# A change to a kernel

A Trainium2 kernel in Tile. Each change is traced through the code before it is run; then its result is given, and at the end why.

## The inputs

From the reference program:

~~~python
D_MODEL = 1024
BATCH = 1
SEQ = 512
DEPTH = 2
CHUNK = 64
EPS = 1e-6
ROPE_THETA = 10000.0
N_BRANCH = 3
GM_GROUPS = 4
GM_GROUP_DIM = 128
GM_WIDTH = GM_GROUPS * GM_GROUP_DIM
GM_BLOCK = 128
ATT_HEADS = 4
ATT_HEAD_DIM = 128
ATT_WIDTH = ATT_HEADS * ATT_HEAD_DIM
IDX_HEADS = 8
IDX_DIM = 64
TOPK_MAX = 256
Q_BLOCK = 128
LRU_BLOCKS = 8
LRU_BLOCK_DIM = 64
LRU_WIDTH = LRU_BLOCKS * LRU_BLOCK_DIM
LRU_CONV = 4
LRU_C = 8.0
FFN_DIM = 2816
FFN_CONV = 3
IN_SIZES = (GM_WIDTH, GM_WIDTH, ATT_WIDTH, ATT_WIDTH, ATT_WIDTH,
            IDX_HEADS * IDX_DIM, IDX_DIM, IDX_HEADS, LRU_WIDTH, LRU_WIDTH)
IN_SPLITS = tuple(int(v) for v in np.cumsum(IN_SIZES)[:-1])
D_IN = int(sum(IN_SIZES))
BRANCH_WIDTH = 512
kernel_name = 'hybrid_gmlp_dsa_rglru_convffn_block'
_first_inputs = setup_inputs
_narrow_inputs = setup_inputs
~~~

The reference program's inputs, by name, type and shape:

~~~text
x: float32 [1, 512, 1024]
c: float32 [1, 1024]
w_mod: float32 [2, 1024, 6144]
b_mod: float32 [2, 6144]
g_pre1: float32 [2, 1024]
g_post1: float32 [2, 1024]
w_in: float32 [2, 1024, 4168]
gm_v_g: float32 [2, 512]
gm_w_s: float32 [2, 4, 128, 128]
gm_b_s: float32 [2, 4, 128]
lru_conv_w: float32 [2, 4, 512]
lru_conv_b: float32 [2, 512]
lru_w_r: float32 [2, 8, 64, 64]
lru_b_r: float32 [2, 512]
lru_w_i: float32 [2, 8, 64, 64]
lru_b_i: float32 [2, 512]
lru_lam: float32 [2, 512]
w_branch: float32 [2, 3, 512, 1024]
w_gate: float32 [2, 1024, 3072]
b_gate: float32 [2, 3072]
w_o: float32 [2, 1024, 1024]
g_pre2: float32 [2, 1024]
g_post2: float32 [2, 1024]
ffn_w_up: float32 [2, 1024, 5632]
ffn_conv_w: float32 [2, 3, 5632]
ffn_conv_b: float32 [2, 5632]
ffn_w_down: float32 [2, 2816, 1024]
~~~

## The kernel

This version passes the check below. Parts that the changes do not touch are left out, as marked.

~~~python
from contextlib import ExitStack
import numpy as np
import concourse.bass as bass
import concourse.tile as tile
from concourse import mybir
from concourse._compat import with_exitstack
F32 = mybir.dt.float32
F32R = mybir.dt.float32r
I32 = mybir.dt.int32
AF = mybir.ActivationFunctionType
ALU = mybir.AluOpType
AX = mybir.AxisListType
P = 128
D = 1024
KT = D // P
SEQ = 512
TB = SEQ // P
DEPTH = 2
FFN = 2816
FT = FFN // P
EPS = 1e-6
NEG = -1.0e30
TOPK = 128
C_Q, C_K, C_V, C_QI, C_KI, C_WI, C_LX, C_LG = 1024, 1536, 2048, 2560, 3072, 3136, 3144, 3656
O_CW, O_CB, O_BR, O_BI, O_LAM, O_GV, O_BG, O_FW, O_FB, O_WI, O_SH = (
    0, 16, 20, 24, 28, 32, 36, 60, 192, 236, 300)
NCOL = 316
# ... lines 28 to 35 stand in the diff
        for p in range(4):
            r += [("gate", b, 2 * p), ("gate", b, 2 * p + 1), ("br", b, p)]
        return r
    n += branch(2)
    n += [("v", t) for t in range(4)]
    for j in range(4):
        n += [("k", j), ("q", j)]
    n += branch(0) + branch(1)
    n += [("wo", k) for k in range(KT)]
    for j in range(FT):
        n += [("up", j), ("up", FT + j)]
    n += [("dn", k) for k in range(FT)]
    return n
UNITS = unit_names()
NU = len(UNITS)
@with_exitstack
def trunk_kernel(ctx: ExitStack, tc: tile.TileContext, x, cc, wm, wu, cp, rows, gmw, gmb, lruw, cst, out):
    nc = tc.nc
# ... lines 54 to 61 stand in the diff
    pp = ctx.enter_context(tc.tile_pool(name="pp", bufs=8, space=bass.MemoryType.PSUM))
    dp = ctx.enter_context(tc.tile_pool(name="dp", bufs=1, space=bass.MemoryType.DRAM))
    ctx.enter_context(tc.manual_schedule())
    V, A_, G_, T_ = nc.vector, nc.scalar, nc.gpsimd, nc.tensor
    cnt = [0]
    def nm(s):
        cnt[0] += 1
        return f"{s}_{cnt[0]}"
    def S(dt=F32, shape=None):
        return sp.tile(shape or [P, 512], dt, tag="S", name=nm("s"), bufs=NS)
    def small(w=8, dt=F32):
        return sp.tile([P, w], dt, tag="sm", name=nm("sm"), bufs=40)
    def bank(shape=None):
        return pp.tile(shape or [P, 512], F32, tag="ps", name=nm("ps"))
    def act(o, i, f, bias=0.0, scale=1.0, acc=None):
        if acc is None:
            A_.activation(o, i, f, bias=bias, scale=scale)
        else:
            A_.activation(o, i, f, bias=bias, scale=scale, accum_out=acc)
    def copy(o, i, scale=1.0):
        A_.activation(o, i, AF.Copy, scale=scale)
    def tt(o, a, b, op, eng=None):
        (eng or V).tensor_tensor(o, a, b, op)
    def ts(o, a, s1, s2, op0, op1=None, eng=None):
        if op1 is None:
            (eng or V).tensor_scalar(o, a, s1, None, op0=op0)
        else:
            (eng or V).tensor_scalar(o, a, s1, s2, op0=op0, op1=op1)
    def stt(o, a, s, b, op0, op1):
        V.scalar_tensor_tensor(o, a, s, b, op0=op0, op1=op1)
# ... lines 92 to 101 stand in the diff
            self.nd = 0
            self.ncv = 0
            self.hold = None
            self.st = {}
# ... lines 106 to 112 stand in the diff
                self.nd += 1
        def conv(self, upto):
            lim = (self.cur if self.hold is None else self.hold) + RB
            while self.ncv < min(upto, lim, DEPTH * NU):
                self.dma(self.ncv + 1)
                t = self.st.pop(self.ncv)
                h = wp.tile([P, 1024], F32R, tag="wh", name=nm("wh"), bufs=RB)
# ... lines 120 to 126 stand in the diff
            assert UNITS[self.cur % NU][0] == kind, (UNITS[self.cur % NU], kind)
            self.conv(self.cur + 1 + LA)
            w = self.w.pop(self.cur)
            self.cur += 1
            return w
    W = Stream()
    class Bg:
# ... lines 134 to 141 stand in the diff
                while budget > 0 and t[1] <= self.slot:
                    try:
                        c = next(t[0])
                    except StopIteration:
                        self.tasks.remove(t)
                        break
                    if c < 0:
                        t[1] = self.slot - c
                    else:
                        budget -= c
        def drain(self):
            for t in self.tasks:
                for _ in t[0]:
                    pass
            self.tasks = []
        def finish(self, gen):
            for t in list(self.tasks):
                if t[0] is gen:
                    for _ in gen:
# ... lines 161 to 184 stand in the diff
    cos_i, sin_i = ks[:, K_CI:K_CI + 512], ks[:, K_SI:K_SI + 512]
    craw = one.tile([P, KT], F32, name="craw")
# ... lines 187 to 192 stand in the diff
    G_.memset(bias0, 0.0)
    G_.memset(bias0[0:64, 64:128], NEG)
    xd = dp.tile([TB, P, D], F32, name="xd")
    mod = {}
# ... lines 197 to 238 stand in the diff
        hT[0] = one.tile([P, KT, 512], F32R, tag="hh", name=nm("hh"))
        hT[1] = one.tile([P, KT, 512], F32R, tag="hl", name=nm("hl"))
    def sumsq(srcs):
        s = small(2)
# ... lines 243 to 254 stand in the diff
            sl = slice(hf * 512, (hf + 1) * 512)
            stt(t, xs[hf], y, mod["A", s][:, sl], M, M)
            tt(t, t, mod["B", s][:, sl], AD, G_)
            xa.append(t)
        return xa
    def norm_out(tb, xa):
        for hf in range(2):
            p = bank([P, 4, P])
            for i in range(4):
                T_.transpose(p[:, i, :], xa[hf][:, i * P:(i + 1) * P], ident)
            oh = hT[0][:, hf * 4:hf * 4 + 4, tb * P:(tb + 1) * P]
# ... lines 266 to 277 stand in the diff
        for _ in range(n):
            w = W.get(kind)
            p = bank()
            cm(p, w, 0, 256)
            us.append((w, p))
        return us
    def finish_halves(us):
        for w, p in us:
            cm(p, w, 256, 256)
            carry.append(p)
    def col(kind, budget=2.0):
        if carry:
            p = carry.pop(0)
            return p
        p = bank()
        w = W.get(kind)
        cm(p, w)
        return p
# ... lines 296 to 356 stand in the diff
        copy(r[64:128], p[0:64])
        d = S()
        tt(d, p, cs, M)
        tt(r, r, sn, M, G_)
        tt(d, d, r, AD, G_)
        return d
    def indexer(qi, kih, wi, res):
        for i in (3, 2, 1):
            n = P * (i + 1)
            acc = S()
            for h in range(8):
                p = bank()
                mm(p[:, :n], qi[h // 2][:, i * P:(i + 1) * P], kih[h % 2][:, :n], True, True)
                if h == 0:
                    r = acc
# ... lines 372 to 387 left out
            cur = sc
            for it in range(TOPK // 8):
                m = m8[:, it * 8:it * 8 + 8]
                V.max(m, cur[:, :n])
                if it < TOPK // 8 - 1:
                    V.match_replace(wk[:, :n], m, cur[:, :n], -3.0e38)
                cur = wk
                yield 1.2 * n / 512
            t = m8[:, TOPK - 1:TOPK]
            need = small(1)
            V.tensor_scalar(junk2[:, :TOPK], m8, t, None, op0=ALU.is_equal, op1=AD, accum_out=need)
            eq = S()
            gt = S()
            ts(eq[:, :n], sc[:, :n], t, None, ALU.is_equal)
            ts(gt[:, :n], sc[:, :n], t, 1.0, ALU.is_gt, SU)
            V.tensor_tensor_scan(wk[:, :n], eq[:, :n], eq[:, :n], 0.0, AD, ALU.max)
            yield 1.4
            stt(wk[:, :n], wk[:, :n], need, eq[:, :n], ALU.is_le, M)
            tt(gt[:, :n], gt[:, :n], wk[:, :n], AD)
            b = S()
# ... lines 408 to 415 stand in the diff
                mm(p, wts[wi_][:, t * P:(t + 1) * P], xc[t], True, True)
                o = S()
                act(o, p, AF.Sigmoid, bias=lw[:, ob + t:ob + t + 1])
                lst.append(o)
            yield 0.1
        sp8, sp4 = softplus(lw)
        aa = []
        for t in range(4):
            tt(ii[t], ii[t], xc[t], M, G_)
            a = S()
            act(a, rr[t], AF.Exp, scale=sp8[:, t:t + 1])
            act(rr[t], rr[t], AF.Tanh, scale=sp4[:, t:t + 1])
            aa.append(a)
            yield 0.5
        for t in range(4):
            V.tensor_scalar(rr[t], rr[t], 1e-34, None, op0=ALU.max)
            act(rr[t], rr[t], AF.Sqrt)
            yield 0.5
        for t in range(4):
            stt(rr[t], aa[t], 1.0, rr[t], AD, M)
# ... lines 436 to 442 stand in the diff
        na = small(4)
        V.tensor_scalar(na, lam, -1.0, None, op0=M)
        tt(na, na, lam, ALU.min)
        e = small(4)
        act(e, na, AF.Exp)
        z = small(4)
        V.tensor_scalar(z, e, 2.0, None, op0=AD)
        V.reciprocal(z, z)
        tt(z, z, e, M)
        z2 = small(4)
        tt(z2, z, z, M)
        s = small(4)
        V.memset(s, 2.0 / 17)
        for k in (15, 13, 11, 9, 7, 5, 3, 1):
            tt(s, s, z2, M)
            V.tensor_scalar(s, s, 2.0 / k, None, op0=AD)
        tt(s, s, z, M)
        m = small(4)
        V.tensor_scalar(m, lam, -1.0, 0.0, op0=M, op1=ALU.max)
        tt(s, s, m, AD)
        s8, s4 = small(4), small(4)
        V.tensor_scalar(s8, s, -8.0, None, op0=M)
        V.tensor_scalar(s4, s, 4.0, None, op0=M)
        return s8, s4
    def ln_tok(g):
        st = small(6)
        V.bn_stats(st, g)
# ... lines 470 to 479 stand in the diff
                mm(p[:, n, :], vh[n][:, g * P:(g + 1) * P], ws[:, g * P:(g + 1) * P], True, True)
            t = S(shape=[P, 4, P])
            bb = bs[:, g * P:(g + 1) * P][:, None, :].to_broadcast([P, 4, P])
            stt(t, p, lw[:, O_GV + g:O_GV + g + 1], bb, M, AD)
            t2 = t.rearrange("p a b -> p (a b)")
            tt(t2, t2, u[g], M, G_)
            yh, yl = S(F32R), S(F32R)
# ... lines 487 to 496 stand in the diff
            mx = small(1)
            V.tensor_tensor_reduce(s[:, :n], p[:, :n], bias[i][:, :n], P ** -0.5, -3.0e38, AD, ALU.max, mx)
            nmx = small(1)
            V.tensor_scalar(nmx, mx, -1.0, None, op0=M)
            sm = small(1)
            act(s[:, :n], s[:, :n], AF.Exp, bias=nmx, acc=sm)
# ... lines 503 to 566 stand in the diff
        xc = []
        for t in range(4):
            p = col("lx")
            o = S()
            c = lambda tap: lw[:, O_CW + tap * 4 + t:O_CW + tap * 4 + t + 1]
            act(o, p, AF.Identity, bias=lw[:, O_CB + t:O_CB + t + 1], scale=c(3))
            for d in (1, 2, 3):
# ... lines 574 to 583 stand in the diff
            act(o, p, AF.Gelu_apprx_tanh)
            gl.append(o)
            B.pump(3.0)
        ws, bs = S(), S()
        nc.sync.dma_start(ws, gmw[l])
        V.memset(ws[64:128].rearrange("p (g t) -> p g t", g=4)[:, :, 0:64], 0.0)
        srcb = gmb[l]
        nc.sync.dma_start(bs, bass.AP(tensor=srcb.tensor, offset=srcb.offset, ap=[[0, P], [1, 512]]))
# ... lines 592 to 603 stand in the diff
        vh = []
        for p in tok_units("gv"):
# ... lines 606 to 633 stand in the diff
            for pr in range(4):
                th = []
                for j in (2 * pr, 2 * pr + 1):
                    p = col("gate")
                    t = S()
                    act(t, p, AF.Tanh, bias=bg2[:, b * 8 + j:b * 8 + j + 1], scale=0.5)
                    th.append(t)
# ... lines 641 to 653 stand in the diff
                    else:
                        stt(th[i], th[i], 1.0, p, AD, M)
                        tt(m[j], m[j], th[i], AD, None if last else G_)
                    if last:
                        a, c = S(F32R), S(F32R)
                        copy(a, m[j], 0.5)
                        stt(c, m[j], 0.5, a.bitcast(F32), M, SU)
# ... lines 661 to 667 stand in the diff
            o = S()
            copy(o, p)
# ... lines 670 to 683 stand in the diff
            B.drain()
            return yb
        branch(1, get_yb, False, True, 2.5)
        B.drain()
        xs = []
        for tb in range(TB):
            xs.append([S(), S()])
# ... lines 691 to 703 stand in the diff
            c = lambda tap: lw[:, O_FW + tap * 44 + j:O_FW + tap * 44 + j + 1]
            act(o, p, AF.Identity, bias=lw[:, O_FB + j:O_FB + j + 1], scale=c(2))
            for d in (1, 2):
                stt(o[:, d:], p[:, :512 - d], c(2 - d), o[:, d:], M, AD)
            return o
        for j in range(FT):
            zg = conv3(col("up"), j)
            act(zg, zg, AF.Silu)
            B.pump(1.3)
            zv = conv3(col("up"), FT + j)
            tt(zg, zg, zv, M, G_)
            aj.append(zg)
            B.pump(1.3)
        B.drain()
        def act_split(k):
            yh, yl = S(F32R), S(F32R)
            split(yh, yl, aj[k])
            aj[k] = None
            return yh, yl
        pre = {}
        def hl_of(k):
            for kk in range(k, min(k + 2, FT)):
# ... lines 726 to 753 stand in the diff
    w_o, up, dn = a["w_o"], a["ffn_w_up"], a["ffn_w_down"]
    wu = np.zeros((DEPTH, NU, P, 1024), f)
    def tile_of(w):
        return w.reshape(KT, P, P).transpose(1, 0, 2).reshape(P, 1024)
    def pair_of(w):
        return w.reshape(2, P, 512).transpose(1, 0, 2).reshape(P, 1024)
    for l in range(DEPTH):
        wi = w_in[l]
        for i, u in enumerate(UNITS):
            k, j = u[0], u[1]
            if k in ("lx", "lg", "gu", "q", "k"):
                c0 = {"lx": C_LX, "lg": C_LG, "gu": 0, "q": C_Q, "k": C_K}[k] + j * P
                wu[l, i] = tile_of(wi[:, c0:c0 + P])
            elif k == "qi":
                w = wi[:, C_QI + j * P:C_QI + (j + 1) * P].reshape(D, 2, 2, 32).transpose(0, 2, 1, 3)
# ... lines 769 to 773 left out
            elif k in ("gv", "v"):
                c0 = 512 if k == "gv" else C_V
                wu[l, i] = pair_of(wi[j * 256:(j + 1) * 256, c0:c0 + 512])
            elif k == "gate":
                c0 = j * D + u[2] * P
# ... lines 779 to 784 left out
            elif k == "up":
                wu[l, i] = tile_of(up[l][:, j * P:(j + 1) * P])
            elif k == "dn":
                wu[l, i] = dn[l][j * P:(j + 1) * P]
    cp = np.zeros((DEPTH, P, NCOL), f)
    def cols(v):
        return v.reshape(-1, P).T
    for l in range(DEPTH):
        c = cp[l]
        c[:, O_CW:O_CW + 16] = cols(a["lru_conv_w"][l])
        c[:, O_CB:O_CB + 4] = cols(a["lru_conv_b"][l])
        c[:, O_BR:O_BR + 4] = cols(a["lru_b_r"][l])
        c[:, O_BI:O_BI + 4] = cols(a["lru_b_i"][l])
        c[:, O_LAM:O_LAM + 4] = cols(a["lru_lam"][l])
        c[:, O_GV:O_GV + 4] = cols(a["gm_v_g"][l])
        c[:, O_BG:O_BG + 24] = cols(a["b_gate"][l])
# ... lines 801 to 806 stand in the diff
        for i, n in enumerate(("g_pre1", "g_post1", "g_pre2", "g_post2")):
            rows[l * 10 + 6 + i] = a[n][l]
    gmw = a["gm_w_s"].transpose(0, 3, 1, 2).reshape(DEPTH, P, 512)
    gmb = a["gm_b_s"].reshape(DEPTH, 512)
    lruw = np.zeros((DEPTH, 2, P, 4, P), f)
    for i, n in enumerate(("lru_w_r", "lru_w_i")):
        w = a[n].reshape(DEPTH, 4, 2, 64, 64)
        for e in range(2):
            lruw[:, i, e * 64:(e + 1) * 64, :, e * 64:(e + 1) * 64] = w[:, :, e].transpose(0, 2, 1, 3)
    lruw = lruw.reshape(DEPTH, 2, P, 512)
    k = np.zeros((P, NCST), f)
# ... lines 818 to 822 left out
    for oc, os_, dim, idx in ((K_CA, K_SA, 128, p % 64), (K_CI, K_SI, 64, p % 32)):
# ... lines 824 to 835 left out
def kernel(**inputs):
# ... lines 837 to 841 left out
    for n in _INS:
        a = np.ascontiguousarray(laid[n])
        arrays[f"in_{n}_dram"] = a
        args.append(nc.dram_tensor(f"in_{n}_dram", a.shape, mybir.dt.from_np(a.dtype), kind="ExternalInput").ap())
    args.append(nc.dram_tensor("out_0_dram", (TB, P, D), F32, kind="ExternalOutput").ap())
# ... lines 847 to 850 left out
~~~

## The check

Each version is built for the chip and then run in the instruction-level simulator with its race detector on. The run must end, and the outputs must be finite and agree with the reference within bounds. A version can fail by a data race, a semaphore race, a deadlock, NaN or inf, wrong values, a read of memory that it has not written, or a refusal by the build. The simulator fills memory that was never written with NaN and refuses most reads of bytes that still belong to an earlier tile. Tile gives a tile its slot at its first write; tiles of one tag take their slots in the order in which the code first writes them, while other ready work may be reordered; a deadlock over slots is found when the kernel is built.

## Change 1, to the kernel above

~~~diff
--- before.py
+++ after.py
@@ -28,8 +28,9 @@
 K_ID, K_ONE, K_M, K_CA, K_SA, K_CI, K_SI = 0, 128, 256, 258, 770, 1282, 1794
 NCST = 2306
 def unit_names():
-    n = [("qi", j) for j in range(4)] + [("ki", 0)]
-    n += [("lx", j) for j in range(4)] + [("lg", j) for j in range(4)]
+    n = [("lx", j) for j in range(4)]
+    n += [("qi", j) for j in range(4)] + [("ki", 0)]
+    n += [("lg", j) for j in range(4)]
     n += [("gv", t) for t in range(4)] + [("gu", j) for j in range(4)]
     def branch(b):
         r = []
@@ -54,8 +55,9 @@
     RB = 5
     LA = 3
     NS = 39
-    TAIL = 3
-    NHALF = 2
+    NST = 6
+    TAIL = 4
+    NHALF = 3
     one = ctx.enter_context(tc.tile_pool(name="one", bufs=1))
     wp = ctx.enter_context(tc.tile_pool(name="wp", bufs=1))
     sp = ctx.enter_context(tc.tile_pool(name="sp", bufs=1))
@@ -92,10 +94,19 @@
     M, AD, SU = ALU.mult, ALU.add, ALU.subtract
     def mm(o, l, r, start, stop):
         T_.matmul(o, l, r, start=start, stop=stop)
-    def mm3(o, lh, ll, rh, rl, start, stop):
+    def mm3(o, l, r, start, stop):
+        (lh, ll), (rh, rl) = l, r
         T_.matmul(o, lh, rh, start=start, stop=False)
         T_.matmul(o, ll, rh, start=False, stop=False)
         T_.matmul(o, lh, rl, start=False, stop=stop)
+    class Weight:
+        def __init__(self, hi, lo):
+            self.hi, self.lo = hi, lo
+        def __call__(self, c0, n):
+            if len(self.hi) == 1:
+                return self.hi[0][:, c0:c0 + n], self.lo[0][:, c0:c0 + n]
+            i, c = divmod(c0, 512)
+            return self.hi[i][:, c:c + n], self.lo[i][:, c:c + n]
     class Stream:
         def __init__(self):
             self.cur = 0
@@ -106,7 +117,7 @@
             self.w = {}
         def dma(self, upto):
             while self.nd < min(upto, DEPTH * NU):
-                t = wp.tile([P, 1024], F32, tag="wst", name=nm("wst"), bufs=4)
+                t = wp.tile([P, 1024], F32, tag="wst", name=nm("wst"), bufs=NST)
                 l, u = divmod(self.nd, NU)
                 nc.sync.dma_start(t, wu[l, u])
                 self.st[self.nd] = t
@@ -120,7 +131,22 @@
                 lo = wp.tile([P, 1024], F32R, tag="wl", name=nm("wl"), bufs=RB)
                 copy(h, t)
                 tt(lo, t, h.bitcast(F32), SU)
-                self.w[self.ncv] = (h, lo)
+                self.w[self.ncv] = Weight([h], [lo])
+                self.ncv += 1
+                self.dma(self.ncv + 4)
+        def extra(self, n):
+            for _ in range(n):
+                self.dma(self.ncv + 1)
+                t = self.st.pop(self.ncv)
+                hs, ls = [], []
+                for i in range(2):
+                    h, lo = S(F32R), S(F32R)
+                    sl = slice(i * 512, (i + 1) * 512)
+                    copy(h, t[:, sl])
+                    tt(lo, t[:, sl], h.bitcast(F32), SU, G_)
+                    hs.append(h)
+                    ls.append(lo)
+                self.w[self.ncv] = Weight(hs, ls)
                 self.ncv += 1
                 self.dma(self.ncv + 4)
         def get(self, kind):
@@ -134,8 +160,8 @@
         def __init__(self):
             self.tasks = []
             self.slot = 0
-        def add(self, gen):
-            self.tasks.append([gen, 0])
+        def add(self, gen, first=False):
+            self.tasks.insert(0 if first else len(self.tasks), [gen, 0])
         def pump(self, budget):
             self.slot += 1
             for t in list(self.tasks):
@@ -161,24 +187,12 @@
                         pass
                     self.tasks.remove(t)
     B = Bg()
-    def rsqrt(h, n=1):
-        i = small(n, I32)
-        V.tensor_scalar(i, h.bitcast(I32), 1, None, op0=ALU.arith_shift_right)
-        y = small(n)
-        V.tensor_scalar(y.bitcast(I32), i, -1.0, float(0x5F375A86 - 0x00400000 - (1 << 31)), op0=M, op1=AD)
-        for _ in range(3):
-            t = small(n)
-            if n == 1:
-                stt(t, y, h, y, M, M)
-            else:
-                tt(t, y, h, M)
-                tt(t, t, y, M)
-            y2 = small(n)
-            stt(y2, t, 1.5, y, SU, M)
-            y = y2
+    def rsqrt(h):
+        y = small(1)
+        G_.tensor_tensor(y, h, mhalf, ALU.pow)
         return y
     ks = one.tile([P, NCST], F32, name="ks")
-    nc.sync.dma_start(ks, cst)
+    nc.sync.dma_start(ks[:, :K_CA], cst[:, :K_CA])
     ident = ks[:, K_ID:K_ID + P]
     ones = ks[:, K_ONE:K_ONE + P]
     cos_a, sin_a = ks[:, K_CA:K_CA + 512], ks[:, K_SA:K_SA + 512]
@@ -187,6 +201,8 @@
     nc.sync.dma_start(craw, cc)
     cact = one.tile([P, KT], F32, name="cact")
     act(cact, craw, AF.Silu)
+    mhalf = one.tile([P, 1], F32, name="mhalf")
+    G_.memset(mhalf, -0.5)
     junk = one.tile([P, 512], F32, name="junk")
     junk2 = one.tile([P, TOPK], F32, name="junk2")
     bias0 = one.tile([P, P], F32, name="bias0")
@@ -197,42 +213,51 @@
     def row(t, r, half):
         src = rows[r, half * 512:(half + 1) * 512]
         nc.sync.dma_start(t, bass.AP(tensor=src.tensor, offset=src.offset, ap=[[0, P], [1, 512]]))
+    def mod_row(l, v, acc, hf, o):
+        kind = v % 3
+        sl = slice(hf * 512, (hf + 1) * 512)
+        b = S()
+        row(b, l * 10 + v, hf)
+        g = None
+        if kind:
+            g = S()
+            row(g, l * 10 + 6 + (v // 3) * 2 + (kind - 1), hf)
+        p = bank()
+        mm(p, ones, acc[:, sl], True, True)
+        if kind == 0:
+            tt(o[:, sl], p, b, AD)
+        else:
+            if kind == 1:
+                stt(b, p, 1.0, b, AD, AD)
+            else:
+                tt(b, p, b, AD)
+            tt(o[:, sl], b, g, M, G_)
+    def mod_acc(acc, t, k):
+        if k == 0:
+            ts(acc, t, cact[:, 0:1], None, M)
+        else:
+            stt(acc, t, cact[:, k:k + 1], acc, M, AD)
     def mod_task(l, v, key):
         st = {}
         def load(k):
-            t = wp.tile([P, 1024], F32, tag="ms", name=nm("ms"), bufs=2)
+            t = wp.tile([P, 1024], F32, tag="wst", name=nm("ms"), bufs=NST)
             nc.sync.dma_start(t, wm[l, k * P:(k + 1) * P, v * D:(v + 1) * D])
             st[k] = t
         load(0)
         acc = one.tile([P, 1024], F32, tag="acc", name=nm("acc"))
+        yield -1
         for k in range(KT):
             if k + 1 < KT:
                 load(k + 1)
-            t = st.pop(k)
-            if k == 0:
-                ts(acc, t, cact[:, 0:1], None, M)
-            else:
-                stt(acc, t, cact[:, k:k + 1], acc, M, AD)
+            mod_acc(acc, st.pop(k), k)
             yield 1.2
-        kind = v % 3
-        o = one.tile([P, 1024], F32, tag="BAG"[kind], name=nm("mod"))
+            yield -1
+        yield -2
+        o = one.tile([P, 1024], F32, tag="BAG"[v % 3], name=nm("mod"))
         for hf in range(2):
-            sl = slice(hf * 512, (hf + 1) * 512)
-            b = S()
-            row(b, l * 10 + v, hf)
-            p = bank()
-            mm(p, ones, acc[:, sl], True, True)
-            if kind == 0:
-                tt(o[:, sl], p, b, AD)
-            else:
-                g = S()
-                row(g, l * 10 + 6 + (v // 3) * 2 + (kind - 1), hf)
-                if kind == 1:
-                    stt(b, p, 1.0, b, AD, AD)
-                else:
-                    tt(b, p, b, AD)
-                tt(o[:, sl], b, g, M, G_)
+            mod_row(l, v, acc, hf, o)
             yield 0.7
+            yield -1
         mod[key] = o
     hT = [None, None]
     def new_h():
@@ -243,12 +268,11 @@
         for i, a in enumerate(srcs):
             act(junk, a, AF.Square, acc=s[:, i:i + 1])
         h0 = small(1)
-        ts(h0, s[:, 0:1], 0.5 / D, 0.5 * EPS, M, AD)
+        ts(h0, s[:, 0:1], 1.0 / D, EPS, M, AD)
         h = small(1)
-        stt(h, s[:, 1:2], 0.5 / D, h0, M, AD)
+        stt(h, s[:, 1:2], 1.0 / D, h0, M, AD)
         return rsqrt(h)
-    def norm_in(xs, s):
-        y = sumsq(xs)
+    def norm_in(xs, y, s):
         xa = []
         for hf in range(2):
             t = S()
@@ -266,12 +290,11 @@
             ol = hT[1][:, hf * 4:hf * 4 + 4, tb * P:(tb + 1) * P]
             copy(oh, p)
             tt(ol, p, oh.bitcast(F32), SU)
+    def hs(k, c0, n):
+        return hT[0][:, k, c0:c0 + n], hT[1][:, k, c0:c0 + n]
     def cm(ps, w, c0=0, n=512):
-        wh, wl = w
-        hh, hl = hT
         for k in range(KT):
-            mm3(ps[:, c0:c0 + n], wh[:, k * P:(k + 1) * P], wl[:, k * P:(k + 1) * P],
-                hh[:, k, c0:c0 + n], hl[:, k, c0:c0 + n], k == 0, k == KT - 1)
+            mm3(ps[:, c0:c0 + n], w(k * P, P), hs(k, c0, n), k == 0, k == KT - 1)
     carry = []
     def start_halves(kind, n):
         us = []
@@ -296,61 +319,61 @@
     def split(o_h, o_l, src, eng=None):
         copy(o_h, src)
         tt(o_l, src, o_h.bitcast(F32), SU, eng)
-    def boundary(xs_of, s, kind):
-        pend = None
-        us = []
-        for tb in range(TB):
-            xa = norm_in(xs_of(tb), s)
-            if pend is not None:
-                norm_out(*pend)
-            pend = (tb, xa)
-        us = start_halves(kind, NHALF)
-        norm_out(*pend)
-        finish_halves(us)
-    def tok_phase(kind, nk, hl_of, post, s, nxt):
+    def tok_phase(kind, nk, hl_of, xs, g, s, nxt, store=None):
         ps = [[bank() for _ in range(2)] for _ in range(TB)]
         for k in range(nk - TAIL):
             a = hl_of(k)
-            wh, wl = W.get(kind)
+            w = W.get(kind)
             for tb in range(TB):
                 tsl = slice(tb * P, (tb + 1) * P)
                 for hf in range(2):
-                    fs = slice(hf * 512, (hf + 1) * 512)
-                    mm3(ps[tb][hf], a[0][:, tsl], a[1][:, tsl], wh[:, fs], wl[:, fs], k == 0, False)
+                    mm3(ps[tb][hf], (a[0][:, tsl], a[1][:, tsl]), w(hf * 512, 512), k == 0, False)
         W.hold = W.cur
         ws = [(hl_of(k), W.get(kind)) for k in range(nk - TAIL, nk)]
-        pend = []
         if nxt:
+            W.conv(W.cur + 1)
+            W.extra(NHALF - 1)
             new_h()
-        for tb in range(TB):
+        og, y1, y2, xa = {}, {}, {}, {}
+        def mms(tb):
             tsl = slice(tb * P, (tb + 1) * P)
             for hf in range(2):
-                fs = slice(hf * 512, (hf + 1) * 512)
-                for i, (a, (wh, wl)) in enumerate(ws):
-                    mm3(ps[tb][hf], a[0][:, tsl], a[1][:, tsl], wh[:, fs], wl[:, fs], False, i == TAIL - 1)
-            xs = post(tb, ps[tb])
+                for i, (a, w) in enumerate(ws):
+                    mm3(ps[tb][hf], (a[0][:, tsl], a[1][:, tsl]), w(hf * 512, 512), False, i == TAIL - 1)
+        def s1(tb):
+            og[tb] = []
+            for hf in range(2):
+                t = S()
+                tt(t, ps[tb][hf], g[:, hf * 512:(hf + 1) * 512], M)
+                og[tb].append(t)
+            y1[tb] = sumsq(ps[tb])
+        def s2(tb):
+            for hf in range(2):
+                stt(xs[tb][hf], og[tb][hf], y1[tb], xs[tb][hf], M, AD)
+                if store is not None:
+                    nc.sync.dma_start(store[tb, :, hf * 512:(hf + 1) * 512], xs[tb][hf])
+            del og[tb]
             if nxt:
-                xa = norm_in(xs, s)
-                if pend:
-                    norm_out(*pend.pop())
-                pend.append((tb, xa))
-            W.conv(W.cur + LA)
+                y2[tb] = sumsq(xs[tb])
+        def s3(tb):
+            xa[tb] = norm_in(xs[tb], y2[tb], s)
+        def s4(tb):
+            norm_out(tb, xa.pop(tb))
+        for tb in range(TB):
+            mms(tb)
+            if nxt and tb >= 2:
+                s4(tb - 2)
+            s1(tb)
+            if nxt and tb >= 1:
+                s3(tb - 1)
+            s2(tb)
         W.hold = None
-        del ws, ps
         if nxt:
+            s3(TB - 1)
+            s4(TB - 2)
             us = start_halves(nxt, NHALF)
-            norm_out(*pend.pop())
+            s4(TB - 1)
             finish_halves(us)
-    def residual(tb, ps, xs, g):
-        og = []
-        for hf in range(2):
-            t = S()
-            tt(t, ps[hf], g[:, hf * 512:(hf + 1) * 512], M)
-            og.append(t)
-        y = sumsq(ps)
-        for hf in range(2):
-            stt(xs[hf], og[hf], y, xs[hf], M, AD)
-        return xs
     def rope(p, cs, sn):
         r = S()
         copy(r[0:64], p[64:128])
@@ -408,8 +431,9 @@
             ts(b[:, :n], gt[:, :n], -NEG, None, M)
             res[i] = b
             yield 1.4
-    def lru(l, xc, lw, wts, res):
+    def lru(l, xc, lw, wts, gl, res):
         rr, ii = [], []
+        yield -2
         for t in range(4):
             for wi_, ob, lst in ((0, O_BR, rr), (1, O_BI, ii)):
                 p = bank()
@@ -436,7 +460,15 @@
             tt(ii[t], ii[t], rr[t], M)
             yield 1.2
             V.tensor_tensor_scan(xc[t], aa[t], ii[t], 0.0, M, AD)
-            res.append(xc[t])
+            yield 0.6
+        while len(gl) < 4:
+            yield -1
+        for t in range(4):
+            tt(xc[t], xc[t], gl[t], M)
+            yh, yl = S(F32R), S(F32R)
+            split(yh, yl, xc[t], G_)
+            res.append((yh, yl))
+            gl[t] = None
             yield 0.6
     def softplus(lw):
         lam = lw[:, O_LAM:O_LAM + 4]
@@ -470,10 +502,16 @@
         mv = small(2)
         V.bn_aggr(mv, st)
         h = small(1)
-        ts(h, mv[:, 1:2], 0.5, 0.5 * EPS, M, AD)
+        V.tensor_scalar(h, mv[:, 1:2], EPS, None, op0=AD)
         y = rsqrt(h)
         ts(g, g, mv[:, 0:1], y, SU, M)
     def gmlp_mix(lw, vh, u, ws, bs, res):
+        for o in vh:
+            ln_tok(o)
+            yield 1.2
+        while len(u) < 4:
+            yield -1
+        yield -2
         for g in range(4):
             p = bank([P, 4, P])
             for n in range(4):
@@ -487,10 +525,12 @@
             split(yh, yl, t2, G_)
             res.append((yh, yl))
             yield 0.7
-    def attention(hd, q, k, v, bias, res):
-        o = bank()
-        for i in range(TB):
+    def attention(qk, v, bias, res):
+        pairs = [(hd, i) for hd in range(4) for i in range(TB)]
+        st, o = {}, {}
+        def score(hd, i):
             n = P * (i + 1)
+            q, k = qk[hd]
             p = bank()
             mm(p[:, :n], q[:, i * P:(i + 1) * P], k[:, :n], True, True)
             s = S()
@@ -503,64 +543,57 @@
             r = small(1)
             V.reciprocal(r, sm)
             ts(s[:, :n], s[:, :n], r, None, M, eng=G_)
-            yield 0.8 * n / 512 + 0.3
-            yield -1
+            st[hd, i] = s
+            if i == TB - 1:
+                qk[hd] = None
+        def flip(hd, i):
+            s = st.pop((hd, i))
+            n = P * (i + 1)
             pt = bank()
             for kb in range(i + 1):
                 T_.transpose(pt[:, kb * P:(kb + 1) * P], s[:, kb * P:(kb + 1) * P], ident)
             sT = S()
             copy(sT[:, :n], pt[:, :n])
+            st[hd, i] = sT
+        def values(hd, i):
+            sT = st.pop((hd, i))
+            if i == 0:
+                o[hd] = bank()
+            for kb in range(i + 1):
+                mm(o[hd][:, i * P:(i + 1) * P], v[kb][:, hd * P:(hd + 1) * P], sT[:, kb * P:(kb + 1) * P],
+                   kb == 0, kb == i)
+            if i == TB - 1:
+                yh, yl = S(F32R), S(F32R)
+                p = o.pop(hd)
+                copy(yh, p)
+                tt(yl, p, yh.bitcast(F32), SU)
+                res[hd] = (yh, yl)
+        for n in range(len(pairs) + 3):
+            if n < len(pairs):
+                while len(qk) <= pairs[n][0]:
+                    yield -1
+                if pairs[n][1] == 0:
+                    yield -2
+                score(*pairs[n])
+            if 2 <= n < len(pairs) + 2:
+                flip(*pairs[n - 2])
+            if n >= 3:
+                values(*pairs[n - 3])
+            yield 1.0
             yield -1
-            for kb in range(i + 1):
-                mm(o[:, i * P:(i + 1) * P], v[kb][:, hd * P:(hd + 1) * P], sT[:, kb * P:(kb + 1) * P],
-                   kb == 0, kb == i)
-        yh, yl = S(F32R), S(F32R)
-        copy(yh, o)
-        tt(yl, o, yh.bitcast(F32), SU)
-        res[hd] = (yh, yl)
-        yield 0.6
-    def layer(l):
-        L = {}
-        lw = one.tile([P, NCOL], F32, tag="lw", name=nm("lw"))
-        nc.sync.dma_start(lw, cp[l])
+    def mods(lst):
+        for l, v, key in lst:
+            yield from mod_task(l, v, key)
+    def layer(l, lw):
+        if lw is None:
+            lw = one.tile([P, NCOL], F32, tag="lw", name=nm("lw"), bufs=2)
+            nc.sync.dma_start(lw, cp[l])
         bg2 = one.tile([P, 24], F32, tag="bg2", name=nm("bg2"))
         V.tensor_scalar(bg2, lw[:, O_BG:O_BG + 24], 0.5, None, op0=M)
         wih = one.tile([P, 64], F32R, tag="wih", name=nm("wih"))
         wil = one.tile([P, 64], F32R, tag="wil", name=nm("wil"))
         copy(wih, lw[:, O_WI:O_WI + 64])
         tt(wil, lw[:, O_WI:O_WI + 64], wih.bitcast(F32), SU)
-        if l == 0:
-            B.add(mod_task(0, 2, ("G", 0)))
-            B.add(mod_task(0, 4, ("A", 1)))
-            B.add(mod_task(0, 3, ("B", 1)))
-        else:
-            B.add(mod_task(l, 2, ("G", 0)))
-            B.add(mod_task(l, 4, ("A", 1)))
-            B.add(mod_task(l, 3, ("B", 1)))
-        mods = B.tasks
-        B.tasks = []
-        qi = []
-        for j in range(4):
-            qi.append(rope(col("qi"), cos_i, sin_i))
-            B.pump(2.0)
-        kr = rope(col("ki"), cos_i, sin_i)
-        pw = bank([P, TB, 8])
-        for tb in range(TB):
-            for k in range(KT):
-                mm3(pw[:, tb, :], hT[0][:, k, tb * P:(tb + 1) * P], hT[1][:, k, tb * P:(tb + 1) * P],
-                    wih[:, k * 8:k * 8 + 8], wil[:, k * 8:k * 8 + 8], k == 0, k == KT - 1)
-        wi = one.tile([P, TB, 8], F32, tag="wi", name=nm("wi"))
-        V.tensor_copy(wi, pw)
-        kih = []
-        for e in range(2):
-            t = S()
-            act(t, kr, AF.Identity, scale=ks[:, K_M + e:K_M + e + 1])
-            kih.append(t)
-        bias = {0: bias0}
-        idx = indexer(qi, kih, wi, bias)
-        del qi, kih, kr
-        B.add(idx)
-        B.pump(2.0)
         lrw = [S(), S()]
         for i in range(2):
             nc.sync.dma_start(lrw[i], lruw[l, i])
@@ -574,10 +607,31 @@
                 stt(o[:, d:], p[:, :512 - d], c(3 - d), o[:, d:], M, AD)
             xc.append(o)
             B.pump(2.5)
-        hc = []
-        B.add(lru(l, xc, lw, lrw, hc))
+        yc, gl = [], []
+        B.add(lru(l, xc, lw, lrw, gl, yc))
         del xc, lrw
-        gl = []
+        qi = []
+        for j in range(4):
+            qi.append(rope(col("qi"), cos_i, sin_i))
+            B.pump(2.0)
+        kr = rope(col("ki"), cos_i, sin_i)
+        pw = bank([P, TB, 8])
+        for tb in range(TB):
+            for k in range(KT):
+                mm3(pw[:, tb, :], hs(k, tb * P, P), (wih[:, k * 8:k * 8 + 8], wil[:, k * 8:k * 8 + 8]),
+                    k == 0, k == KT - 1)
+        wi = one.tile([P, TB, 8], F32, tag="wi", name=nm("wi"))
+        V.tensor_copy(wi, pw)
+        kih = []
+        for e in range(2):
+            t = S()
+            act(t, kr, AF.Identity, scale=ks[:, K_M + e:K_M + e + 1])
+            kih.append(t)
+        bias = {0: bias0}
+        idx = indexer(qi, kih, wi, bias)
+        del qi, kih, kr
+        B.add(idx)
+        B.pump(2.0)
         for t in range(4):
             p = col("lg")
             o = S()
@@ -592,12 +646,11 @@
         def tok_units(kind):
             ps = [bank() for _ in range(TB)]
             for t in range(4):
-                wh, wl = W.get(kind)
+                w = W.get(kind)
                 for tb in range(TB):
                     for i in range(2):
                         k = 2 * t + i
-                        mm3(ps[tb], hT[0][:, k, tb * P:(tb + 1) * P], hT[1][:, k, tb * P:(tb + 1) * P],
-                            wh[:, i * 512:(i + 1) * 512], wl[:, i * 512:(i + 1) * 512], k == 0, k == KT - 1)
+                        mm3(ps[tb], hs(k, tb * P, P), w(i * 512, 512), k == 0, k == KT - 1)
                 if t < 3:
                     B.pump(3.0)
             return ps
@@ -606,28 +659,17 @@
             o = S()
             act(o, p, AF.Gelu_apprx_tanh)
             vh.append(o)
-        for o in vh:
-            ln_tok(o)
-        u = []
+        u, ya = [], []
+        mix = gmlp_mix(lw, vh, u, ws, bs, ya)
+        B.add(mix, True)
         for t in range(4):
             p = col("gu")
             o = S()
             act(o, p, AF.Gelu_apprx_tanh)
             u.append(o)
             B.pump(3.0)
-        ya = []
-        mix = gmlp_mix(lw, vh, u, ws, bs, ya)
-        B.tasks.insert(0, [mix, 0])
         del vh, u, ws, bs
-        B.drain()
-        yc = []
-        for t in range(4):
-            tt(hc[t], hc[t], gl[t], M)
-            yh, yl = S(F32R), S(F32R)
-            split(yh, yl, hc[t])
-            yc.append((yh, yl))
-        del hc, gl
-        B.tasks.extend(mods)
+        B.add(mods([(l, 2, ("G", 0)), (l, 4, ("A", 1)), (l, 3, ("B", 1))]))
         m = [None] * 8
         mh = [None] * 8
         def branch(b, ys, first, last, budget):
@@ -641,13 +683,12 @@
                     B.pump(budget)
                 if callable(ys):
                     ys = ys()
-                wh, wl = W.get("br")
+                w = W.get("br")
                 for i in range(2):
                     j = 2 * pr + i
                     p = bank()
                     for k in range(4):
-                        o = (i * 4 + k) * P
-                        mm3(p, wh[:, o:o + P], wl[:, o:o + P], ys[k][0], ys[k][1], k == 0, k == 3)
+                        mm3(p, w((i * 4 + k) * P, P), ys[k], k == 0, k == 3)
                     if first:
                         m[j] = S()
                         stt(m[j], th[i], 1.0, p, AD, M)
@@ -661,7 +702,11 @@
                         mh[j] = (a, c)
                         m[j] = None
                 B.pump(budget)
-        branch(2, yc, True, False, 2.5)
+        def get_yc():
+            while len(yc) < 4:
+                B.pump(10.0)
+            return yc
+        branch(2, get_yc, True, False, 2.5)
         del yc[:]
         v = []
         for p in tok_units("v"):
@@ -670,14 +715,14 @@
             v.append(o)
         yb = [None] * 4
         B.finish(idx)
+        qk = []
+        B.add(attention(qk, v, bias, yb), True)
         for j in range(4):
             kk = rope(col("k"), cos_a, sin_a)
             B.pump(2.0)
-            qq = rope(col("q"), cos_a, sin_a)
-            B.add(attention(j, qq, kk, v, bias, yb))
-            del qq, kk
+            qk.append((rope(col("q"), cos_a, sin_a), kk))
             B.pump(2.0)
-        v = None
+        v = kk = None
         branch(0, ya, False, False, 2.5)
         del ya[:]
         def get_yb():
@@ -691,13 +736,12 @@
             src = x if l == 0 else xd
             for hf in range(2):
                 nc.sync.dma_start(xs[tb][hf], src[tb, :, hf * 512:(hf + 1) * 512])
-        tok_phase("wo", KT, lambda k: mh[k], lambda tb, ps: residual(tb, ps, xs[tb], mod["G", 0]), 1, "up")
+        tok_phase("wo", KT, lambda k: mh[k], xs, mod["G", 0], 1, "up")
         del mh[:]
-        mods = [mod_task(l, 5, ("G", 1))]
+        lst = [(l, 5, ("G", 1))]
         if l + 1 < DEPTH:
-            mods += [mod_task(l + 1, 1, ("A", 0)), mod_task(l + 1, 0, ("B", 0))]
-        for g in mods:
-            B.add(g)
+            lst += [(l + 1, 1, ("A", 0)), (l + 1, 0, ("B", 0))]
+        B.add(mods(lst))
         aj = []
         def conv3(p, j):
             o = S()
@@ -726,28 +770,64 @@
                 if kk not in pre:
                     pre[kk] = act_split(kk)
             return pre.pop(k)
-        def post2(tb, ps):
-            r = residual(tb, ps, xs[tb], mod["G", 1])
-            dst = out if l == DEPTH - 1 else xd
-            for hf in range(2):
-                nc.sync.dma_start(dst[tb, :, hf * 512:(hf + 1) * 512], r[hf])
-            return r
-        tok_phase("dn", FT, hl_of, post2, 0, "qi" if l + 1 < DEPTH else None)
-    xs0 = []
-    for tb in range(TB):
-        xs0.append([S(), S()])
-        for hf in range(2):
-            nc.sync.dma_start(xs0[tb][hf], x[tb, :, hf * 512:(hf + 1) * 512])
-    for _ in mod_task(0, 1, ("A", 0)):
-        pass
-    for _ in mod_task(0, 0, ("B", 0)):
-        pass
+        last = l == DEPTH - 1
+        tok_phase("dn", FT, hl_of, xs, mod["G", 1], 0, None if last else "lx", out if last else xd)
+    def big(tag, n):
+        return wp.tile([P, 1024], F32, tag=tag, name=nm("m0"), bufs=n)
+    m0 = {}
+    for i, v in enumerate((1, 0)):
+        for k in range(KT):
+            n = i * KT + k
+            t = big("wst", NST) if n < NST else big("wh", RB) if n < NST + RB else big("wl", RB)
+            nc.sync.dma_start(t, wm[0, k * P:(k + 1) * P, v * D:(v + 1) * D])
+            m0[v, k] = t
+        if i == 0:
+            xs0 = []
+            for tb in range(TB):
+                xs0.append([S(), S()])
+                for hf in range(2):
+                    nc.sync.dma_start(xs0[tb][hf], x[tb, :, hf * 512:(hf + 1) * 512])
+            lw0 = one.tile([P, NCOL], F32, tag="lw", name=nm("lw"), bufs=2)
+            nc.sync.dma_start(lw0, cp[0])
+    acc = one.tile([P, 1024], F32, tag="acc", name=nm("acc"))
+    for k in range(KT):
+        mod_acc(acc, m0.pop((1, k)), k)
+    oa = one.tile([P, 1024], F32, tag="A", name=nm("mod"))
+    for hf in range(2):
+        mod_row(0, 1, acc, hf, oa)
+    accb = one.tile([P, 1024], F32, tag="acc", name=nm("acc"))
+    ys = [sumsq(xs0[tb]) for tb in range(TB)]
+    for hf in range(2):
+        for tb in range(TB):
+            stt(xs0[tb][hf], xs0[tb][hf], ys[tb], oa[:, hf * 512:(hf + 1) * 512], M, M)
+    for k in range(KT):
+        mod_acc(accb, m0.pop((0, k)), k)
+    W.dma(LA)
+    nc.sync.dma_start(ks[:, K_CA:], cst[:, K_CA:])
+    W.conv(LA)
     new_h()
-    W.conv(LA)
-    boundary(lambda tb: xs0[tb], 0, "qi")
-    xs0 = None
+    pc = bank()
+    hb = []
+    def turn(k):
+        p = bank([P, TB, P])
+        hf, c = divmod(k * P, 512)
+        for tb in range(TB):
+            T_.transpose(p[:, tb, :], xs0[tb][hf][:, c:c + P], ident)
+        hb.append(p)
+    for k in range(KT - 1):
+        turn(k)
+    for k in range(KT):
+        mm(pc[:, k:k + 1], accb[:, k * P:(k + 1) * P], ones[:, 0:1], True, True)
+    bc = small(8)
+    tt(bc, pc[:, :8], lw0[:, O_SH:O_SH + 8], AD)
+    turn(KT - 1)
+    for k in range(KT):
+        p = hb[k].rearrange("p a b -> p (a b)")
+        act(hT[0][:, k, :], p, AF.Identity, bias=bc[:, k:k + 1])
+        stt(hT[1][:, k, :], p, bc[:, k:k + 1], hT[0][:, k, :].bitcast(F32), AD, SU)
+    del hb, xs0, m0
     for l in range(DEPTH):
-        layer(l)
+        layer(l, lw0 if l == 0 else None)
 def lay_out(a):
     f = np.float32
     w_in, w_gate, w_br = a["w_in"], a["w_gate"], a["w_branch"]
@@ -801,6 +881,7 @@
         c[:, O_FW:O_FW + 132] = cols(a["ffn_conv_w"][l])
         c[:, O_FB:O_FB + 44] = cols(a["ffn_conv_b"][l])
         c[:, O_WI:O_WI + 64] = w_in[l][:, C_WI:C_WI + 8].reshape(KT, P, 8).transpose(1, 0, 2).reshape(P, 64)
+        c[:, O_SH:O_SH + 8] = cols(a["b_mod"][l][:D])
     rows = np.zeros((DEPTH * 10, D), f)
     for l in range(DEPTH):
         rows[l * 10:l * 10 + 6] = a["b_mod"][l].reshape(6, D)
~~~

### Trace

1. Hunks in order.
- `unit_names`: `lx` first, then `qi`, `ki`, `lg`.
- Constants: `NST=6`, `TAIL=4`, `NHALF=3`; `NS=39`, `RB=5`, `LA=3` stay.
- `mm3` takes pairs. `Weight` wraps one 1024-wide or two 512-wide tiles. `extra` puts converted weights into tag `S`.
- `B.add` gets `first`. `rsqrt` becomes a GpSimd pow with `mhalf`. `ks` loads in two DMAs.
- `mod_row` and `mod_acc` are split out; mod loads move from tag `ms` (2) to `wst`.
- `tok_phase` is staged as `s1`..`s4`. `lru` makes the `yc` pairs. `gmlp_mix` does the layer norms. `attention` is one generator over 16 pairs.
- `layer`: one drain goes away. Startup: 16 tiles over `wst`/`wh`/`wl`, with the shift added after transposition from `lw0[:, O_SH...]`. `lay_out` fills `O_SH`.

2. Space, in bytes per partition: `wst` 24576, `wh`+`wl` 40960, `S` 39·2048=79872, `sm` 1280, `hh`+`hl` 32768, A/B/G 12288, `acc` 4096, `ks` 9224, `lw` 2·1264=2528. `bg2`, `wih`, `wil`, `craw`, `cact`, `mhalf`, `junk`, `junk2`, `bias0`, `wi` make 3876. With `m8` (512) and each slot rounded up to 32 bytes, the sum is 212064 against about 208 KiB. Growth over the passing code is 1312, since 8192 moved from `ms` to `wst`. It fits with about 800 spare. The indexer's lines 372 to 387 are left out and unchanged.

3. Unit order against use: layer 0 calls `col("lx")` four times, then `qi`, `ki`, `lg`, `gv`, `gu`, matching the list. For layer 1 `start_halves("lx", 3)` takes units 0..2, three come from `carry`, the fourth from `W.get`. The `up` units are one kind.

4. `wst` slots: after any conversion `nd = ncv+4`, so 4 stream tiles are live. A mod task holds one between pumps and two inside a step. Total 6 = `NST`. `mods` chains its tasks, so no two interleave and tag `acc` (one slot) is not contested.

5. `wh`/`wl` in `tok_phase`, with h = `W.hold`. The four tail gets convert up to min(cur+4, h+5), ending at h+5: four tail units and one next. `W.conv(W.cur+1)` does nothing; `extra(2)` puts h+5 and h+6 in `S`. `start_halves` then gets h+4..h+6 and converts h+7, h+8, h+9. Live `wh`: h+4 and those three, 4 of 5; the tail's readers are already in the code. `del ws, ps` is gone. Does release need it? The old loop called `norm_out`'s `bank()` while `ps` named all eight banks, and Tile's release depends on accessors, so it does not.

6. Banks in `tok_phase`: eight `ps`. At tb=2, `s4(0)` needs two, and `ps[0]` was last read in `s1(0)`. At tb=3 likewise `ps[1]`. Afterwards three halves plus two of `s4(3)`. The halves read tokens 0..255, written by `s4(0)` and `s4(1)`. `s3(tb-1)` follows `s2(tb-1)`, which makes `y2`.

7. Startup banks: `pc` is called first but first written after `turn(0..6)`. That gives 7+1=8. `turn(7)` needs a ninth, and `hb[0]` is still unread. The free one is `pc`, whose last reader `tt(bc, pc[:, :8], ...)` stands before `turn(KT - 1)`. Slots come from a free pool, so this closes.

8. Startup values: `pc[:, k]` is the partition sum of `accb[:, kP+m]` on partition m. `cols(b_mod[:D])` puts element kP+m on the same place; v=0 is the first D. x·y·`oa` is transposed, then `bc` added: the same shift as before. Columns of `pc` each start a group; the Trainium skill's PSUM page says `first_mm` clears bits, not data, so finished columns stay. `O_SH`+8=308 is below 316. `mod["B",0]` is unset in layer 0, but the first `norm_in` uses s=1. Ident, ones and K_M lie below column 258; cos and sin load before `rope`. The 16 startup tiles are all read before `W.conv(LA)` takes `wh`.

9. `rsqrt`: the 0.5 factors vanish along with the Newton step that needed them; `h` is mean+EPS, positive. Both operands are [P,1] in SBUF, so GpSimd may reach them. The Trainium skill does not say that pow is refused there. All new `G_` calls have SBUF operands only.

10. Generators without drains. `lru`: with gates at 0.1, it is past Exp at qi j=2, past Sqrt at j=3, and reaches the `gl` wait at lg t=1. At lg t=3 `gl` has four, and 4·0.6 finishes it; `get_yc` covers any rest. `mix`: three norms at the first gu pump, the fourth at the second, `u` full at the fourth, then `yield -2`. The second following pump, early in branch 2, runs all four groups (2.5, 1.8, 1.1, 0.4). `ya` is complete long before branch 0 indexes it. `B.finish(idx)` precedes attention, so `bias[i]` exists. In the drain, `qk` already has four entries, so no endless yield.

11. Does tag `S` exceed 39, now that the indexer overlaps branch 2? At the `mix` end: th 2, yc 8, ya 8, vh 4, ws/bs 2, u 1, t 1, qi 4, kih 2 = 32, with the indexer past its heads for i=2 (`acc` and one bias): 34. Late branch 2: m and th 8, yc 8, ya 8, qi 4, kih 2, two biases, 32, plus `sc` and `wk`: 34, one transient more. The hidden temporaries are the uncertainty.

12. Attention: m 8, ya 8, v 4, bias 3 = 23. It runs one pair per pump; head 0 leaves `qk` at n=3, before head 3 is appended. At n=6: qk 6, th 1, then s6, s5, sT4, sT3, yh, yl: 36. At rest with a mod row's b and g: 38. Branch 1 ends below 30. FFN: xs 8, aj 22, two conv tiles, b and g: 34. dn: 33 at the first splits.

13. Attention banks: one `o` at a time, since heads are sequential; p and pt are transient. Four token banks plus these stay within 8. Each column slice of `o` finishes its group before the next starts.

14. Weighing: no fault follows from the printed lines. The riskiest new access is `turn(KT - 1)`'s ninth bank, closed by the `bc` read before it. The second risk is the `S` count near 38 with the indexer overlapping, where a deadlock would show. Forecast: the version should pass.

Verdict before the run: it passes the check (chance of passing: 79 in 100).

### Result

The version passed the check.

## Why change 1 passed

A near version deadlocked:

~~~text
DeadlockException: Deadlock detected!
Tile acc_910_4405 (needed by I-4416, InstTensorScalarPtr from kernel.py::89) is waiting for a slot of tag 'acc' of pool 'one' (bufs=1); all of that tag's slots are held by acc_908_4402.
Tile ms_913_4414 (needed by I-4415, InstDMACopy from kernel.py::244) is waiting for a slot of tag 'wst' of pool 'wp' (bufs=6); all of that tag's slots are held by ms_909_4403, ms_912_4411, wst_835_3954, wst_894_4220, wst_898_4251, wst_902_4282.
If the tiles on a line above must be live at the same time, raise bufs= for their tag or give some of them another tag.
  line 927, in kernel: with tile.TileContext(nc) as tc:
~~~

From that version to this one:

~~~diff
--- before.py
+++ after.py
@@ -582,6 +582,6 @@
             yield 1.0
             yield -1
-    def mods(l, lst):
-        for v, key in lst:
+    def mods(lst):
+        for l, v, key in lst:
             yield from mod_task(l, v, key)
     def layer(l, lw):
@@ -670,5 +670,5 @@
             B.pump(3.0)
         del vh, u, ws, bs
-        B.add(mods(l, ((2, ("G", 0)), (4, ("A", 1)), (3, ("B", 1)))))
+        B.add(mods([(l, 2, ("G", 0)), (l, 4, ("A", 1)), (l, 3, ("B", 1))]))
         m = [None] * 8
         mh = [None] * 8
@@ -739,7 +739,8 @@
         tok_phase("wo", KT, lambda k: mh[k], xs, mod["G", 0], 1, "up")
         del mh[:]
-        B.add(mods(l, ((5, ("G", 1)),)))
+        lst = [(l, 5, ("G", 1))]
         if l + 1 < DEPTH:
-            B.add(mods(l + 1, ((1, ("A", 0)), (0, ("B", 0)))))
+            lst += [(l + 1, 1, ("A", 0)), (l + 1, 0, ("B", 0))]
+        B.add(mods(lst))
         aj = []
         def conv3(p, j):
~~~

Easiest to break: tag `wst`, `NST=6`, shared by weight stream and mod loads, plus `acc`, one slot. After a conversion `self.dma(self.ncv + 4)` leaves 4 stream tiles. A mod task keeps one load between pumps and two during a step: 4+2=6, nothing spare. This holds only if one mod task is open.

The line that ensures it is `B.add(mods(lst))`, with `yield from mod_task(l, v, key)`: the layer's (5, G) task and the next layer's A and B tasks form one chain.

The near version added two generators in layer 0. `pump` gives leftover budget to the next task after a negative yield, so the second ran its `load(0)` beside the first. The message shows four `wst_` tiles plus `ms_909_4403` and `ms_912_4411` in all six slots, with `acc_908_4402` holding `acc`. By the numbering, `ms_909` is the second chain's first load: its reader I-4416 needs `acc_910_4405`, which waits for the first chain to finish with `acc_908`. `ms_912` is the first chain's second load, and `ms_913_4414`, written by I-4415 just before I-4416, is the second chain's second load, which waits for a `wst` slot. The first chain cannot finish, because its next `mod_acc`, which reads `ms_912` into `acc_908`, is written after I-4416, and under `tc.manual_schedule()` it stands behind I-4416 on VectorE. Demand was 4+2+1=7.

The slot holders come from the message; the pairing of loads with chains follows from the code. Tile finds such a cycle while building, so nothing reaches a chip.

The trace in hindsight. Step 4 decided it: it recounted 4+2=6 and named the chaining that keeps two mod tasks from opening together, although the last step ranked other risks higher.

False: step 12, "aj 22, two conv tiles, b and g: 34". `aj.append(zg)` follows the product with `zv`, so while both conv tiles live `aj` holds at most 21: 8+21+2+2=33, still under 39.

Step 11 rested on the left-out indexer lines for its temporaries. The pass settles that `S` with 39 slots does not deadlock there, that `pc` frees its bank in time for `turn(KT - 1)`, that the space suffices, and that the checker accepts the GpSimd pow. How pow behaves on a chip: not run.

To carry over. When background generators share a tag with a prefetch stream, count stream tiles plus tiles for each generator that can be open at once. Check that tasks sharing a one-slot tag are chained in one generator when the pump interleaves separate entries.
